# A change to a kernel

A Trainium2 kernel in raw Bass. Each change is traced through the code before it is run; then its result is given, and at the end why.

## The inputs

From the reference program:

~~~python
D_MODEL = 1024
BATCH = 1
SEQ = 256
DEPTH = 1
RWKV_WIDTH = D_MODEL // 2
RWKV_HEAD = 64
RWKV_HEADS = RWKV_WIDTH // RWKV_HEAD
DECAY_RANK = 64
AAA_RANK = 64
GATE_RANK = 128
RWKV_SPLITS = (RWKV_WIDTH, 2 * RWKV_WIDTH, 3 * RWKV_WIDTH,
               3 * RWKV_WIDTH + DECAY_RANK, 3 * RWKV_WIDTH + DECAY_RANK + AAA_RANK)
N_RWKV_COLS = 3 * RWKV_WIDTH + DECAY_RANK + AAA_RANK + GATE_RANK
LNX_EPS = 64e-5
S5_WIDTH = D_MODEL // 2
S5_GROUP = 16
S5_GROUPS = S5_WIDTH // S5_GROUP
S5_STATE = 64
STEP_MIN = 1e-3
STEP_MAX = 1e-1
N_IN_COLS = N_RWKV_COLS + S5_WIDTH + 2 * D_MODEL
D_FF = 256 * ((8 * D_MODEL // 3 + 255) // 256)
CONV_WIDTH = 3
NORM_EPS = 1e-6
DEPTH_2 = 2
CTX_LEN = 256
GRID_W = 64
GLA_HEADS = 4
GLA_KEY = D_MODEL // 2
GLA_VAL = D_MODEL
GLA_DK = GLA_KEY // GLA_HEADS
GLA_DV = GLA_VAL // GLA_HEADS
GLA_GATE_RANK = 16
GLA_TAU = 16.0
GLA_CHUNK = 64
MLA_HEADS = D_MODEL // 128
MLA_Q_RANK = 3 * D_MODEL // 8
MLA_KV_RANK = D_MODEL // 4
MLA_NOPE = 128
def setup_inputs(seed=0):
    out = dict(first_inputs(seed))
    for name, value in second_inputs(seed + 1).items():
        if name != "x":
            out[name + "_2"] = value
    return out
def setup_inputs(seed=0):
    import zlib
    import numpy as np
    out = dict(_drawn_inputs(seed))
    spreads = {}
    factors = {'b_gate': 8.0,
     'rwkv_w2': 8.0,
     'rwkv_lnx_b': 4.528,
     's5_a_re': 8.0,
     's5_b_glu': 8.0,
     'ffn_conv_b': 3.477,
     'ctx_2': 8.0,
     'c_ctx_2': 8.0,
     'b_ada_2': 6.305,
     'b_in_2': 8.0,
     'gla_wa_f_2': 8.0,
     'gla_ba_f_2': 44.443,
     'gla_wa_b_2': 8.0,
     'gla_ba_b_2': 33.67,
     'gla_norm_g_2': 8.0,
     'mla_q_norm_2': 8.0,
     'mla_kv_norm_2': 8.0,
     'mla_wuq_2': 8.0,
     'mla_wukv_2': 6.327,
     'mla_wo_2': 6.447,
     'conv_dw_2': 2.856,
     'conv_db_2': 8.0,
     'conv_ln_g_2': 35.404,
     'conv_ln_b_2': 64.0,
     'ffn_db_2': 8.0}
    for name, (base, spread) in spreads.items():
        noise = np.random.default_rng([zlib.crc32(name.encode()), seed]).standard_normal(out[name].shape)
        drawn = base * np.exp(spread * noise) if base else spread * noise
        out[name] = __import__('jax').numpy.asarray(drawn.astype(out[name].dtype))
    for name, factor in factors.items():
        out[name] = (out[name] * factor).astype(out[name].dtype)
    return out
~~~

## The kernel

This version passes the check below. Parts that the changes do not touch are left out, as marked.

~~~python
from contextlib import ExitStack
import numpy as np
import concourse.bass as bass
from concourse import mybir
P = 128
F32 = mybir.dt.float32
U32 = mybir.dt.uint32
ALU = mybir.AluOpType
ACT = mybir.ActivationFunctionType
AX_X = mybir.AxisListType.X
D = 1024
DT = D // P
# ... lines 13 to 34 left out
IN0 = dict(q=0, k=512, v=1024, r=2048, f=3072, b=3088, cq=3104, ckv=3488, kr=3744, ca=3808, cg=4832, gate=5856)
# ... lines 36 to 38 left out
ADA_OUT_2 = 2
ADA_HEADS = (2, 5)
BLOCKED = ('f1', 'l0', 'l1')
# ... lines 42 to 48 stand in the diff
BANKS = 8
ADA = 6 * D // 512
CONDW = 32 + 2 * (ADA - 1)
# ... lines 52 to 57 left out
def special_cols():
    t = {}
    t["lr"] = ([IN0["f"] + i for i in range(16)] + [-1] * 16 + [IN0["b"] + i for i in range(16)] + [-1] * 16
               + [IN0["kr"] + i for i in range(64)])
# ... lines 62 to 67 left out
def shape_tables():
# ... lines 69 to 99 left out
    part = np.zeros((P, P))
# ... lines 101 to 106 left out
TWO_ROPE = TWO_MASK + 2 * LEVELS * HALF
TWO_TURN = TWO_ROPE + 2 * TX
TWO_COLS = TWO_TURN + 2 * P
# ... lines 110 to 151 left out
        self.tag, self.l, self.up, self.down, self.hn, self.src, self.ready = tag, l, up, down, n // 2, src, ready
        self.z, self.zz, self.u, self.turns, self.down_turns, self.wsum, self.part = z, zz, u, turns, down_turns, wsum, part
# ... lines 154 to 163 left out
        self.tag, self.hn, self.tile, self.wide, self.turns = tag, hn, tile, wide, turns
# ... lines 165 to 170 left out
        self.hn, self.wsum, self.part, self.seq = hn, wsum, part, seq
    def before(self, key, back=1):
# ... lines 173 to 177 left out
    def step(self, name=None):
        self.n += 1
        if name is not None:
            self.table[name] = (self.sem, self.n)
        return 1
def build(nc, t_in, out, known):
    table, stream, slab_last, job_of, slab_at = {}, [], {}, {}, {}
    ctx = ExitStack()
    with ctx:
        total = 53200
        sb = ctx.enter_context(nc.sbuf_tensor("sb", [P, total], F32))
        ps = ctx.enter_context(nc.psum_tensor("ps", [P, BANKS, 512], F32))
        sem = lambda n: ctx.enter_context(nc.semaphore(n))
        vector_steps, scalar_steps, pool_steps = sem("vector_steps"), sem("scalar_steps"), sem("pool_steps")
# ... lines 192 to 219 left out
        eps_col = alloc(4)
# ... lines 221 to 224 left out
        def pc(key, i=0, n=1):
            c = PCOL[(key, i)] if (key, i) in PCOL else PCOL[key + (i,)]
            return par[:, c:c + n]
        pe = act = ve = po = None
        names = dict(loaded, V=vector_steps, A=scalar_steps, G=pool_steps, T=tensor_jobs)
        T, A, V, G = (Steps(x, table) for x in "TAVG")
# ... lines 231 to 234 left out
        def at(step):
            return step_of(step)[1]
# ... lines 237 to 312 left out
        two = alloc(TWO_COLS)
# ... lines 314 to 328 left out
        S = alloc(2, GH, GDV)
        O = alloc(8, 512)
        rg = alloc(8, 512)
        tile_decay = alloc(6, GH)
        lr = alloc(512)
# ... lines 334 to 349 left out
        cq = alloc(3, 512)
        ckv = alloc(2, 512)
        krT = alloc(512)
# ... lines 353 to 361 left out
        sqm = alloc(3, 512)
        rsm = alloc(512)
        smx = alloc(PRS, 4)
        krs = alloc(TX)
        gtm = alloc(2, 512)
# ... lines 367 to 380 left out
        down2, wsum2, part2 = alloc(3 * (FT // 2) * TX), [alloc(3, 4, P) for _ in range(2)], alloc(4 * TX)
# ... lines 382 to 384 left out
        z2 = [alloc(2, 2, TX + 2) for _ in range(2)]
        zb2 = [alloc(2, 512) for _ in range(2)]
# ... lines 387 to 396 left out
        in_src, in_pairs, out_src, gate_src, out_pairs, conv_src, mix_src, mix_pairs = [], [], [], [], [], [], [], []
        for l, w in enumerate((512, TX)):
# ... lines 399 to 401 left out
            gate_src.append(Source(("gate0", l), w // 2, lambda k: H[:, k, :], H, turns_at(e_top + 7168, w // 2)))
# ... lines 403 to 406 left out
            mix_src.append(Source(("mix", l), w // 2, lambda k: Y[:, k, :], Y, turns_at(after_gct, w // 2)))
            mix_pairs.append(Pairs(w // 2, sums_at(b2_mark + 8960), parts_at(b2_mark + 8960 + 3072, w // 2),
# ... lines 409 to 415 stand in the diff
        assert gla_top <= total, gla_top
        rwv = lambda i: rk[:, i * RT:(i + 1) * RT, :]
# ... lines 418 to 420 left out
        def open_job(key, hold=False):
            while jobs[0] % BANKS in held:
                jobs[0] += 1
            b = jobs[0] % BANKS
            jobs[0] += 1
            if hold:
                held.add(b)
            if b in bank_job:
                pe.wait_ge(*step_of(("free", bank_job[b])))
            bank_job[b] = key
            job_of[key] = b
            return ps[:, b, :]
        open_slabs = []
        def close_job(key):
            for s in open_slabs:
                slab_last[s] = ("job", key)
            open_slabs.clear()
            return T.step(("job", key))
# ... lines 439 to 496 left out
        def t_up_blocks(f, m):
            key, hn = f.key(m), f.hn
            src = lambda r, c: lambda k: f.src[:, 4 * r + k, f.cols(c)]
            turn = lambda i: lambda k: f.turns[:, i, k, :]
            a11, a12 = block_row((key, 1), f.up, f.l, 0, 4, m * P)
            b = open_job((key, "b"))[:, 0:hn]
            part_product(b, a11, src(0, 0), True).then_inc(tensor_jobs, T.step(("job", (key, "P1"))))
# ... lines 504 to 509 left out
            part_product(c, sums[0], turn(0), True).then_inc(tensor_jobs, T.step(("job", (key, "P5"))))
            pe.wait_ge(vector_steps, at(("S2", key)))
            pe.wait_ge(scalar_steps, at(("P1", key)))
            part_product(b, sums[1], turn(1), False).then_inc(tensor_jobs, T.step(("job", (key, "P6"))))
            a = open_job((key, "a"))[:, 0:hn]
            part_product(a, a12, src(1, 0), True).then_inc(tensor_jobs, T.step(("job", (key, "a"))))
            pe.wait_ge(vector_steps, at(("S3", key)))
            pe.wait_ge(scalar_steps, at(("P6", key)))
            part_product(b, a21, turn(2), False).then_inc(tensor_jobs, T.step(("job", (key, "P7"))))
            pe.wait_ge(vector_steps, at(("S4", key)))
            pe.wait_ge(scalar_steps, at(("P5", key)))
            part_product(c, sums[2], src(1, 1), False).then_inc(tensor_jobs, T.step(("job", (key, "c"))))
# ... lines 522 to 539 left out
            act.wait_ge(tensor_jobs, at(("job", (key, name))))
# ... lines 541 to 545 left out
            act.wait_ge(tensor_jobs, at(("job", (key, "b"))))
# ... lines 547 to 554 left out
            ve.wait_ge(tensor_jobs, at(("job", (key, "a"))))
# ... lines 556 to 559 left out
            ve.wait_ge(tensor_jobs, at(("job", (key, "c"))))
# ... lines 561 to 570 left out
        def t_pair(g, key, s, name, l, c1, c2, ready=None, first=False, product=part_product):
            hn, x = g.hn, g.seq.index(key) % 2
            src = lambda r, c: lambda k: s.block(r, c, k)
            turn = lambda i: lambda k: s.turns[:, i, k, :]
# ... lines 575 to 578 left out
            product(b, a11, src(0, 0), True).then_inc(tensor_jobs, T.step(("job", (key, "P1"))))
# ... lines 580 to 585 left out
            product(c, sums[0], turn(0), True).then_inc(tensor_jobs, T.step(("job", (key, "P5"))))
            pe.wait_ge(vector_steps, at(("S2", key)))
            pe.wait_ge(scalar_steps, at(("P1", key)))
            product(b, sums[1], turn(1), False).then_inc(tensor_jobs, T.step(("job", (key, "P6"))))
            a = open_job((key, "a"))[:, 0:hn]
            product(a, a12, src(1, 0), True).then_inc(tensor_jobs, T.step(("job", (key, "a"))))
            pe.wait_ge(vector_steps, at(("S3", key)))
            pe.wait_ge(scalar_steps, at(("P6", key)))
            product(b, a21, turn(2), False).then_inc(tensor_jobs, T.step(("job", (key, "P7"))))
            pe.wait_ge(vector_steps, at(("S4", key)))
            pe.wait_ge(scalar_steps, at(("P5", key)))
            product(c, sums[2], src(1, 1), False).then_inc(tensor_jobs, T.step(("job", (key, "c"))))
# ... lines 598 to 611 left out
        def pair_sums(g, i):
            if i < len(g.seq):
                v_block_sums(g.seq[i], g.wsum[i % 2], ("job", (g.seq[i - 2], "b")) if i >= 2 else None)
        def a_pair_part(g, key, i, scale=1.0, bias=None):
            name, bk, read = UP_PARTS[i]
            old = g.before(key)
            act.wait_ge(tensor_jobs, at(("job", (key, name))))
            if old is not None:
                act.wait_ge(vector_steps, at((read, old)))
            src, dst = bank((key, bk))[:, 0:g.hn], g.part[:, i, :]
            if bias is None and scale == 1.0:
                act.copy(dst, src).then_inc(scalar_steps, A.step((name, key)))
            elif bias is None:
                act.activation(dst, src, ACT.Identity, scale=scale).then_inc(scalar_steps, A.step((name, key)))
            else:
                act.activation(dst, src, ACT.Identity, bias=bias, scale=scale).then_inc(scalar_steps, A.step((name, key)))
        def v_pair_parts(g, key, dst, scale=1.0, view=lambda x: x, then=None):
            for name, m, c, part_, job, bk in (("C11", 0, 0, 0, "a", "a"), ("C22", 1, 1, 1, None, None), ("C12", 0, 1, 2, "c", "c")):
                if job is None:
                    ve.wait_ge(scalar_steps, at(("P7", key)))
                    ve.tensor_tensor(dst(m, c), view(g.part[:, 1, :]), view(g.part[:, 3, :]), ALU.add).then_inc(vector_steps, V.step((name, key)))
                else:
                    ve.wait_ge(scalar_steps, at(("P1" if part_ == 0 else "P6", key)))
                    ve.wait_ge(tensor_jobs, at(("job", (key, job))))
                    src = view(bank((key, bk))[:, 0:g.hn])
                    if scale == 1.0:
                        ve.tensor_tensor(dst(m, c), view(g.part[:, part_, :]), src, ALU.add).then_inc(vector_steps, V.step((name, key)))
                    else:
                        ve.scalar_tensor_tensor(out=dst(m, c), in0=src, scalar=scale, in1=view(g.part[:, part_, :]),
                                                op0=ALU.mult, op1=ALU.add).then_inc(vector_steps, V.step((name, key)))
                    table[("free", (key, bk))] = table[(name, key)]
                if then is not None:
                    then(m, c)
        def t_down_blocks(f, p):
            o, hn = {}, f.hn
            for j, (k0, half) in enumerate(DOWN):
# ... lines 648 to 652 left out
                turn = lambda i: lambda k: f.down_turns[:, i, 4 * j + k, :]
# ... lines 654 to 669 left out
                        ins.then_inc(tensor_jobs, T.step(("job", (f.tag, "dn", p, bk))))
# ... lines 671 to 685 left out
        def v_down_parts(f, p, dst, store=None, first_done=None):
# ... lines 687 to 694 left out
                ve.wait_ge(tensor_jobs, at(("job", key)))
                return bank(key)[:, x * f.hn:(x + 1) * f.hn]
            def done(bk):
# ... lines 698 to 723 left out
        def project(key, name, l, ms, kt, rhs, n, ready=None):
            o = open_job(key)
            for i, c in enumerate(ms):
                for k in range(kt):
                    if ready is not None and i == 0:
                        pe.wait_ge(*step_of(ready(k)))
                    w = tile(name, l, k * P, c)
                    ins = pe.matmul(o[:, i * n:(i + 1) * n], w, rhs(k), start=(k == 0), stop=(k == kt - 1))
                    slab_done(ins, i == len(ms) - 1 and k == kt - 1)
            ins.then_inc(tensor_jobs, close_job(key))
# ... lines 734 to 743 left out
                            ins.then_inc(tensor_jobs, T.step(("job", key)) if j < len(jobs_) - 1 else close_job(key))
# ... lines 745 to 754 left out
                        ins.then_inc(tensor_jobs, T.step(("job", key)) if j < len(jobs_) - 1 else close_job(key))
        def bank(key):
            return ps[:, job_of[key], :]
        def ones_sum(key, src, kt, n, stat="ones"):
            o = open_job(key)
            for k in range(kt):
                ins = pe.matmul(o[:, 0:n], C[stat], src(k), start=(k == 0), stop=(k == kt - 1))
            ins.then_inc(tensor_jobs, close_job(key))
# ... lines 763 to 768 left out
        def both_tables():
            act.add_instruction(mybir.InstLoadActFuncSet(name=nc.get_next_instruction_name(), engine=mybir.EngineType.Activation, act_func_set_id=LN_EXP_SET))
        def a_rstd(tag):
            both_tables()
            act.wait_ge(tensor_jobs, at(("job", (tag, "ms"))))
# ... lines 774 to 786 left out
        def v_norm(tag, src, dst, gain, resid=None):
# ... lines 788 to 806 left out
        def a_proj1(which, js):
            for j in js:
                dst = Ubr[:, 2 * j:2 * j + 2, :] if which == "u" else pj[:, 2 * j:2 * j + 2, 1:TX + 1]
                act.wait_ge(tensor_jobs, at(("job", (which, j))))
                act.copy(dst, bank((which, j)).rearrange("p (a b) -> p a b", b=TX)).then_inc(scalar_steps, A.step(("free", (which, j))))
        def a_gate1(j):
            act.wait_ge(tensor_jobs, at(("job", ("g", j))))
# ... lines 814 to 833 left out
                    act.wait_ge(tensor_jobs, at(("job", (n, j))))
# ... lines 835 to 838 left out
                act.wait_ge(tensor_jobs, at(("job", ("zg", j))))
# ... lines 840 to 849 left out
            act.wait_ge(tensor_jobs, at(("job", ("ss", 1))))
# ... lines 851 to 903 left out
                ve.wait_ge(tensor_jobs, at(("job", ("ss", j))))
# ... lines 905 to 933 left out
                ve.wait_ge(tensor_jobs, at(("job", ("bo", j))))
# ... lines 935 to 956 left out
                    act.wait_ge(tensor_jobs, at(("job", ("tr", n, tt))))
# ... lines 958 to 985 left out
                    ve.wait_ge(tensor_jobs, at(("job", ("gr", n, e))))
# ... lines 987 to 1021 left out
            act.wait_ge(tensor_jobs, at(("job", ("ch", s, e))))
# ... lines 1023 to 1026 left out
            ve.wait_ge(tensor_jobs, at(("job", ("ch", s, e))))
# ... lines 1028 to 1030 left out
                ve.tensor_tensor(flat(mats(e, res)), flat(mats(e, res)), o, ALU.add).then_inc(vector_steps, V.step(("free", ("ch", s, e))))
# ... lines 1032 to 1065 left out
                act.wait_ge(tensor_jobs, at(("job", ("w", e))))
# ... lines 1067 to 1070 left out
                act.wait_ge(tensor_jobs, at(("job", ("tat", q))))
# ... lines 1072 to 1076 left out
                act.wait_ge(tensor_jobs, at(("job", ("u0", e))))
# ... lines 1078 to 1130 left out
                    ve.wait_ge(tensor_jobs, at(("job", ("us", c))))
# ... lines 1132 to 1134 left out
                    ve.wait_ge(tensor_jobs, at(("job", ("su", c))))
# ... lines 1136 to 1146 left out
                act.wait_ge(tensor_jobs, at(("job", ("y", c))))
# ... lines 1148 to 1152 left out
                act.wait_ge(tensor_jobs, at(("job", ("yv", j))))
# ... lines 1154 to 1170 left out
                ve.wait_ge(tensor_jobs, at(("job", ("ym", j))))
# ... lines 1172 to 1197 left out
                ve.tensor_scalar(s["t0"], s["th"], 0.5, add, ALU.mult, ALU.add).then_inc(vector_steps, V.step())
# ... lines 1199 to 1210 left out
            ve.tensor_scalar(s["t0"], s["em"], -1.0, 1.0, ALU.mult, ALU.add).then_inc(vector_steps, V.step())
# ... lines 1212 to 1218 left out
            ve.tensor_tensor(s["t0"], s["s"], s["s"], ALU.mult).then_inc(vector_steps, V.step())
# ... lines 1220 to 1239 left out
            ve.tensor_tensor(s["t0"], s["t1"], ai, ALU.mult).then_inc(vector_steps, V.step())
# ... lines 1241 to 1270 left out
                ve.tensor_tensor(s["t0"], ph[:, k, 0, :], ph[:, k, 0, :], ALU.mult).then_inc(vector_steps, V.step())
# ... lines 1272 to 1277 left out
                ve.tensor_tensor(ph[:, k + 1, 0, :], s["t0"], s["t1"], ALU.subtract).then_inc(vector_steps, V.step("rot"))
# ... lines 1279 to 1307 left out
                act.wait_ge(tensor_jobs, at(("job", ("bt", g))))
# ... lines 1309 to 1314 left out
            ve.wait_ge(tensor_jobs, at(("job", ("bu", s))))
# ... lines 1316 to 1318 left out
            ve.tensor_tensor(fwd2, bu, sin, ALU.mult).then_inc(vector_steps, V.step(("free", ("bu", s))))
# ... lines 1320 to 1558 left out
        def hr(n):
            return lambda k: H[:, k, 0:n]
# ... lines 1561 to 1707 left out
            def step(i):
                cols = gate_tmp(ph)[:, i * w:(i + 1) * w]
                if i == 0:
                    both_tables()
                act.wait_ge(scalar_steps, A.n)
                act.activation(cols, cols, ACT.Exp, scale=-1.0).then_inc(scalar_steps, A.step())
                act.wait_ge(scalar_steps, A.n)
                act.activation(cols, cols, ACT.Ln, bias=eps_col[:, 2:3]).then_inc(scalar_steps, A.step(("lsg", l, ph)))
# ... lines 1716 to 2303 left out
        def v_gla_O(l, u, ph, i, d, tt):
            if needs(l, ph, i)[0]:
                for w in range(2):
                    ve.wait_ge(tensor_jobs, at(("job", ("O", l, u, w))))
                    dst = O[:, 4 * w:4 * w + 4, tt * P:(tt + 1) * P]
# ... lines 2309 to 2401 left out
        def a_branch_0(l, n):
# ... lines 2403 to 2406 left out
            for key in g.seq:
                kind, _, m = key
# ... lines 2409 to 2421 left out
        def a_first_gates(l, n):
            for m in range(2):
                act.wait_ge(tensor_jobs, at(("job", ("gt", l, 0, m))))
                act.activation(gate_pair[0][:, m, 0:n], bank(("gt", l, 0, m))[:, 0:n], ACT.Sigmoid,
                               bias=pc(("b_in", l, "gate"), m)).then_inc(scalar_steps, A.step(("free", ("gt", l, 0, m))))
            table[("gates", l, 0)] = table[("free", ("gt", l, 0, 1))]
        def a_gate_close(l, n, key):
            m, buf = key[2], gate_pair[key[2] // 2 % 2]
            act.wait_ge(vector_steps, at(("C12", key)))
            act.activation(buf[:, 0, 0:n], buf[:, 0, 0:n], ACT.Sigmoid, bias=pc(("b_in", l, "gate"), m)).then_inc(scalar_steps, A.step())
            act.activation(buf[:, 1, n // 2:n], buf[:, 1, n // 2:n], ACT.Sigmoid, bias=pc(("b_in", l, "gate"), m + 1)).then_inc(scalar_steps, A.step(("gates", l, m)))
        def v_branch_0(l, n):
            g, hn = out_pairs[l], n // 2
            for i, key in enumerate(g.seq):
# ... lines 2436 to 2438 left out
                kind, _, m = key
# ... lines 2440 to 2457 left out
        def a_gate(l, n, b, m, gbuf):
            act.wait_ge(tensor_jobs, at(("job", ("gt", l, b, m))))
            if m >= 2:
                act.wait_ge(vector_steps, at(("free", ("br2", l, b, m - 2))))
            act.activation(gbuf[:, m % 2, 0:n], bank(("gt", l, b, m))[:, 0:n], ACT.Sigmoid,
                                  bias=pc(("b_in", l, "gate"), b * DT + m)).then_inc(scalar_steps, A.step(("free", ("gt", l, b, m))))
# ... lines 2464 to 2466 left out
        def v_branch_c(l, n):
# ... lines 2468 to 2471 left out
            pair_sums(g, 0)
            v_branch(l, n, 2, gtc, gct, 2)
            for i, m in enumerate((2, 4, 6)):
                pair_sums(g, i + 1)
# ... lines 2476 to 2480 left out
                v_pair_parts(g, key, lambda e, c: gct[:, e, c * hn:(c + 1) * hn], then=gated)
# ... lines 2482 to 2487 left out
        def v_branch(l, n, b, gbuf, tbuf, stop=DT):
            for m in range(stop):
                g_ = gbuf[:, m if b == 2 else m % 2, 0:n]
                ve.wait_ge(scalar_steps, at(("free", ("gt", l, b, m))))
                ve.wait_ge(tensor_jobs, at(("job", ("br2", l, b, m))))
                if b == 0:
                    ve.tensor_tensor(Y[:, m, 0:n], bank(("br2", l, b, m))[:, 0:n], g_, ALU.mult).then_inc(vector_steps, V.step(("free", ("br2", l, b, m))))
                else:
                    ve.tensor_tensor(tbuf[:, m % 2, 0:n], bank(("br2", l, b, m))[:, 0:n], g_, ALU.mult).then_inc(vector_steps, V.step(("free", ("br2", l, b, m))))
# ... lines 2497 to 2517 stand in the diff
            ones_sum(("cqn", l), lambda k: sqm[:, k, 0:n], 3, n)
            t_glu(l, n, 1)
# ... lines 2520 to 2544 stand in the diff
            act.wait_ge(vector_steps, at(("C12", ("cqp", l, 0))))
            act.activation(sqm[:, :, 0:n], cq[:, :, 0:n], ACT.Square).then_inc(scalar_steps, A.step(("cqsq", l)))
            a_glu(l, n, 0)
            both_tables()
            act.wait_ge(tensor_jobs, at(("job", ("cqn", l))))
# ... lines 2550 to 2557 stand in the diff
            act.wait_ge(tensor_jobs, at(("job", ("ckvn", l))))
            act.wait_ge(vector_steps, at(("cqnorm", l)))
            act.activation(rsm, bank(("ckvn", l)), ACT.Ln, bias=eps_col[:, 0:1], scale=1.0 / 256).then_inc(scalar_steps, A.step(("free", ("ckvn", l))))
# ... lines 2561 to 2583 stand in the diff
        def rope(x, turned, key, name=None):
            cos, sin = two[:, TWO_ROPE:TWO_ROPE + TX], two[:, TWO_ROPE + TX:TWO_ROPE + 2 * TX]
            ve.wait_ge(tensor_jobs, at(("job", key)))
            ve.tensor_tensor(turned, bank(key)[:, 0:TX], sin, ALU.mult).then_inc(vector_steps, V.step(("free", key)))
            ve.tensor_tensor(x[:, 0:TX], x[:, 0:TX], cos, ALU.mult).then_inc(vector_steps, V.step())
# ... lines 2589 to 2633 stand in the diff
            project(("qn", l, hd), "mla_wuq_2", l, [hd * 192], 3, lambda k: cq[:, k, 0:n], n)
        def t_mla_kn(l, n, hd):
            project(("kn", l, hd), "mla_wukv_2", l, [hd * 256], 2, lambda k: ckv[:, k, :], 512)
        def t_mla_vh(l, n, hd):
            o = open_job(("vh", l, hd))
            for k in range(2):
                w = tile("mla_wukv_2", l, k * P, hd * 256 + P)
                for tt in range(4):
                    ins = pe.matmul(o[:, tt * P:(tt + 1) * P], ckv[:, k, tt * P:(tt + 1) * P], w, start=(k == 0 and tt == 0),
                                       stop=(k == 1), skip_group_check=True)
            ins.then_inc(tensor_jobs, close_job(("vh", l, hd)))
        def t_mla_qr(l, n, hd):
            if hd % 2 == 0:
                project(("qr", l, hd), "mla_wuq_2", l, [("qr", hd // 2)], 3, lambda k: cq[:, k, 0:n], n)
        def t_mla_qrs(l, n, hd):
            if hd % 2 == 0:
                t_turn(("qrs", l, hd), ("free", ("qr", l, hd)), qr[(hd // 2) % 2])
        def a_mla_qn(l, n, hd):
# ... lines 2652 to 2654 left out
            act.copy(qn[hd % 2][:, 0:n], bank(("qn", l, hd))[:, 0:n]).then_inc(scalar_steps, A.step(("free", ("qn", l, hd))))
        def a_mla_kn(l, n, hd):
            act.wait_ge(tensor_jobs, at(("job", ("kn", l, hd))))
            act.copy(kn[hd % 2], bank(("kn", l, hd))).then_inc(scalar_steps, A.step(("free", ("kn", l, hd))))
        def a_mla_vh(l, n, hd):
# ... lines 2660 to 2662 left out
            act.copy(flat(vh[hd % 2]), bank(("vh", l, hd))).then_inc(scalar_steps, A.step(("free", ("vh", l, hd))))
        def a_mla_qr(l, n, hd):
            if hd % 2 == 0:
# ... lines 2666 to 2668 left out
                act.copy(qr[(hd // 2) % 2][:, 0:n], bank(("qr", l, hd))[:, 0:n]).then_inc(scalar_steps, A.step(("free", ("qr", l, hd))))
# ... lines 2670 to 2674 left out
        def t_mla_scores(l, n, hd, qt, k0):
# ... lines 2676 to 2678 left out
            pe.wait_ge(vector_steps, at(("kr", l)))
# ... lines 2680 to 2746 left out
        def a_mla_o(l, n, hd):
            act.wait_ge(tensor_jobs, at(("job", ("mo", l, hd))))
            act.copy(mO[:, hd, 0:n], bank(("mo", l, hd))[:, 0:n]).then_inc(scalar_steps, A.step(("free", ("mo", l, hd))))
# ... lines 2750 to 2755 left out
            if n == 512:
                return {0: ("qr", "qn"), 1: ("kn",), 2: ("qrs", "vh"), 3: ()}[qt]
            return {0: ("qr", "qn"), 1: ("kn", "qrs", "vh")}[qt]
# ... lines 2759 to 2765 stand in the diff
            last = n // P - 1
            for hd in range(MH + 1):
                for qt, k0 in qtiles(n):
# ... lines 2769 to 2774 left out
                    if (hd, qt) in gates_at(n):
                        t_gate(l, n, 1, gates_at(n).index((hd, qt)))
# ... lines 2777 to 2779 left out
                    if old is not None and old[1] == 0 and old[0] >= 1:
                        t_mla_pv(l, n, old[0] - 1)
            t_mla_pv(l, n, MH - 1)
# ... lines 2783 to 2789 stand in the diff
            for hd in range(MH + 1):
                for qt, k0 in qtiles(n):
# ... lines 2792 to 2794 left out
                    if (hd, qt) in gates_at(n):
                        a_gate(l, n, 1, gates_at(n).index((hd, qt)), gtm)
# ... lines 2797 to 2800 left out
                    if hd < MH:
                        for w in next_parts(n, hd, qt):
# ... lines 2803 to 2812 stand in the diff
                        v_mla_max(l, n, hd, qt, k0)
                    old = later(n, hd, qt, 1)
# ... lines 2815 to 2818 left out
                    if hd < MH:
# ... lines 2820 to 2822 left out
                        v_taps(l, n, done, done + more)
                        done += more
# ... lines 2825 to 2829 left out
        def t_glu(l, n, m):
            project(("cg", l, m), "w_in_2", l, [IN0["cg"] + m * P], DT, hr(n), n)
            project(("ca", l, m), "w_in_2", l, [IN0["ca"] + m * P], DT, hr(n), n)
        def a_glu(l, n, m):
            act.wait_ge(tensor_jobs, at(("job", ("cg", l, m))))
            if m >= 2:
                act.wait_ge(vector_steps, at(("free", ("ca", l, m - 2))))
            act.activation(gtm[:, m % 2, 0:n], bank(("cg", l, m))[:, 0:n], ACT.Sigmoid, bias=pc(("b_in", l, "cg"), m)).then_inc(scalar_steps, A.step(("free", ("cg", l, m))))
        def a_glu_pair(l, n, m):
            act.wait_ge(vector_steps, at(("C12", ("up2", l, m))))
            act.activation(gtm[:, m % 2, 0:n], gtm[:, m % 2, 0:n], ACT.Sigmoid, bias=pc(("b_in", l, "cg"), m)).then_inc(scalar_steps, A.step(("glu", l, m)))
        def v_glu_close(l, m):
            key, hn = ("up2", l, m), glu_pairs[l].hn
            x = hc(m)[:, :, CPAD:CPAD + TX]
            o = [x[:, c, :] if l == 0 else x[:, 0, c * hn:(c + 1) * hn] for c in range(2)]
            ve.wait_ge(pool_steps, at(("hc0", l, m)))
            ve.wait_ge(scalar_steps, at(("glu", l, m)))
            ve.wait_ge(vector_steps, V.n)
            ve.scalar_tensor_tensor(out=o[1], in0=glu_pairs[l].part[:, 1, :], scalar=pc(("b_in", l, "ca"), m), in1=gtm[:, m % 2, hn:2 * hn],
                                    op0=ALU.add, op1=ALU.mult).then_inc(vector_steps, V.step(("ctx", key)))
            ve.wait_ge(tensor_jobs, at(("job", (key, "b"))))
            ve.scalar_tensor_tensor(out=o[0], in0=bank((key, "b"))[:, 0:hn], scalar=pc(("b_in", l, "ca"), m), in1=gtm[:, m % 2, 0:hn],
                                    op0=ALU.add, op1=ALU.mult).then_inc(vector_steps, V.step(("free", (key, "b"))))
            table[("C22", key)] = table[("ctx", key)]
        def v_glu(l, n, m):
            ve.wait_ge(pool_steps, at(("hc0", l, m)))
            ve.wait_ge(tensor_jobs, at(("job", ("ca", l, m))))
            ve.wait_ge(scalar_steps, at(("free", ("cg", l, m))))
            ve.scalar_tensor_tensor(out=hc(m)[:, 0:n // TX, CPAD:CPAD + TX],
                                            in0=bank(("ca", l, m))[:, 0:n].rearrange("p (a b) -> p a b", b=TX),
                                            scalar=pc(("b_in", l, "ca"), m),
                                            in1=gtm[:, m % 2, 0:n].rearrange("p (a b) -> p a b", b=TX),
                                            op0=ALU.add, op1=ALU.mult).then_inc(vector_steps, V.step(("free", ("ca", l, m))))
        def p_pads(l):
            po.wait_ge(vector_steps, at(("gla_unit", l, 7)))
            for m in range(DT):
                if m == CSLOT0 - 2:
                    po.wait_ge(vector_steps, at(("free", ("br2", l, 0, DT - 1))))
                po.memset(conv_slot[m + 2], 0.0).then_inc(pool_steps, G.step(("hc0", l, m)))
        def v_taps(l, n, a, b):
            for t in range(a, b):
                m, j = t // CW * 2, t % CW
                ve.wait_ge(vector_steps, V.n)
                for e in range(2):
                    o_ = acc(m + e)[:, 0:n].rearrange("p (a b) -> p a b", b=TX)
                    s_ = hc(m + e)[:, 0:n // TX, j:j + TX]
                    if j == 0:
                        ve.tensor_scalar(o_, s_, pc(("conv_dw", l, j), m + e), pc(("conv_db", l), m + e), ALU.mult, ALU.add).then_inc(vector_steps, V.step())
                    else:
                        ve.scalar_tensor_tensor(out=o_, in0=s_, scalar=pc(("conv_dw", l, j), m + e), in1=o_,
                                                        op0=ALU.mult, op1=ALU.add).then_inc(vector_steps, V.step(("dwc", l, m + e)))
# ... lines 2881 to 3387 left out
        def _(tensor):
# ... lines 3389 to 3446 left out
        def _(scalar):
# ... lines 3448 to 3498 left out
        def _(vector):
# ... lines 3500 to 3559 left out
        def _(gpsimd):
# ... lines 3561 to 3585 left out
        def _(sp):
# ... lines 3587 to 3601 left out
def _layout(inputs, stream):
# ... lines 3603 to 3610 left out
    one, two = shape_tables()
# ... lines 3612 to 3647 left out
    for i, t in enumerate(stream):
# ... lines 3649 to 3652 left out
        dst = w[i // SLAB, :, i % SLAB, :]
# ... lines 3654 to 3669 left out
def kernel(**inputs):
# ... lines 3671 to 3673 left out
    _, stream, table = make(new, {}, 1024)
    nc, stream, _ = make(new, table, len(stream) // SLAB)
# ... lines 3676 to 3679 left out
~~~

## The check

Each version is built for the chip and then run in the instruction-level simulator with its race detector on. The run must end, and the outputs must be finite and agree with the reference within bounds. A version can fail by a data race, a semaphore race, a deadlock, NaN or inf, wrong values, a read of memory that it has not written, or a refusal by the build. The simulator fills memory that was never written with NaN and refuses most reads of bytes that still belong to an earlier tile. The race detector takes semaphore waits and drains, with what follows from them, as order. Queue order serves between TensorE's matmuls and transposes, except in the row-tile case below; on another engine it does not order a compute instruction's write after an earlier compute instruction's read, whatever the distance. It also counts as data races, when nothing orders them, two engines on one PSUM bank and 32-partition quadrant, reads included; two matmuls from different row tiles of one tiling mode into one bank and quadrant; and two Pool instructions in which different Q7 cores both read or both write the same 16 partitions, the cores being counted from each operand's start partition. A wait on an engine's compute instruction covers its earlier compute instructions. Most reads of SBUF or PSUM bytes last written under another tensor's name are refused, padding included.

## Change 1, to the kernel above

~~~diff
--- before.py
+++ after.py
@@ -42,7 +42,6 @@
 DOWN = [(0, 4), (8, 4), (16, 3)]
 DOWN_BANKS = [("P1", "A", 0), ("P2", "A", 1), ("P6", "B", 0), ("P5", "B", 1), ("P3", "C", 0), ("P7", "D", 0), ("P4", "E", 0)]
 ADA_FFN1 = ()
-GLU_LAYERS = (0,)
 RING = 6
 WARM = 12
 SLAB = 8
@@ -409,7 +408,8 @@
                                    [("cp", l, m) for m in (2, 4, 6)] + [("wp", l, m) for m in (2, 4, 6)]))
         after_turns = e_top + 7168 + 16 * TX
         glu_pairs = [Pairs(w // 2, [area(a, 3, 4, P) for a in (e_top + 7168 - 4 * P - 3 * 4 * P, e_top - 896)], parts_at(after_turns, w // 2),
-                           [("cqp", l, 0)] + ([("ckvp", l, 0)] if l == 0 else []) + [("up2", l, m) for m in range(2, DT)])
+                           ([("up2", l, m) for m in range(6)] + [("cqp", l, 0), ("up2", l, 6), ("ckvp", l, 0), ("up2", l, 7)]) if l == 0
+                           else [("cqp", l, 0)] + [("up2", l, m) for m in range(2, DT)])
                      for l, w in enumerate((512, TX))]
         gate_pair = [area(e_top + 2048 + i * 1024, 1, 2, 512)[:, 0] for i in range(2)]
         assert s5_top <= total - 1024, (rw_top, s5_top)
@@ -2497,21 +2497,38 @@
                     ve.wait_ge(vector_steps, V.n)
                     ve.tensor_tensor(Y[:, m, 0:n], Y[:, m, 0:n], tbuf[:, m % 2, 0:n], ALU.add).then_inc(vector_steps, V.step(("Y", l, b, m)))
                 if b == 1:
-                    t0, step = (68, 7) if l == 0 else (88, 5)
+                    t0, step = (88, 5)
                     v_taps(l, n, min(t0 + step * m, 4 * CW), min(t0 + step * (m + 1), 4 * CW))
             ve.wait_ge(vector_steps, V.n)
+        def t_kr(l):
+            o = open_job(("kr", l))
+            turn = two[:, TWO_TURN:TWO_TURN + P]
+            pe.matmul(o, turn[64:128, :], lr[64:128, :], start=True, stop=True).then_inc(tensor_jobs, close_job(("kr", l)))
+        def t_mla_in_first(l, n):
+            g, s = glu_pairs[l], gate_src[l]
+            for key in g.seq:
+                kind, _, m = key
+                if kind == "up2":
+                    t_pair(g, key, s, "w_in_2", l, IN0["cg"] + m * P, IN0["ca"] + m * P)
+                    if m == 6:
+                        t_turn(("krs", l), ("free", ("kr", l)), krT)
+                        pe.wait_ge(scalar_steps, at(("cqsq", l)))
+                        ones_sum(("cqn", l), lambda k: sqm[:, k, 0:n], 3, n)
+                elif kind == "cqp":
+                    t_pair(g, key, s, "w_in_2", l, IN0["cq"], IN0["cq"] + P)
+                    project(("cq", l, 2), "w_in_2", l, [IN0["cq"] + 2 * P], DT, hr(n), n)
+                    t_kr(l)
+                else:
+                    t_pair(g, key, s, "w_in_2", l, IN0["ckv"], IN0["ckv"] + P)
+            pe.wait_ge(scalar_steps, at(("ckvsq", l)))
+            ones_sum(("ckvn", l), lambda k: sqm[:, k, :], 2, 512)
         def t_mla_in(l, n):
             g, s = glu_pairs[l], gate_src[l]
             t_pair(g, ("cqp", l, 0), s, "w_in_2", l, IN0["cq"], IN0["cq"] + P)
             project(("cq", l, 2), "w_in_2", l, [IN0["cq"] + 2 * P], DT, hr(n), n)
-            if l == 0:
-                t_pair(g, ("ckvp", l, 0), s, "w_in_2", l, IN0["ckv"], IN0["ckv"] + P)
-            else:
-                for m in range(2):
-                    project(("ckv", l, m), "w_in_2", l, [IN0["ckv"] + m * P], DT, hr(512), 512)
-            o = open_job(("kr", l))
-            turn = two[:, TWO_TURN:TWO_TURN + P]
-            pe.matmul(o, turn[64:128, :], lr[64:128, :], start=True, stop=True).then_inc(tensor_jobs, close_job(("kr", l)))
+            for m in range(2):
+                project(("ckv", l, m), "w_in_2", l, [IN0["ckv"] + m * P], DT, hr(512), 512)
+            t_kr(l)
             t_glu(l, n, 0)
             t_turn(("krs", l), ("free", ("kr", l)), krT)
             pe.wait_ge(scalar_steps, at(("cqsq", l)))
@@ -2520,25 +2537,77 @@
             pe.wait_ge(scalar_steps, at(("ckvsq", l)))
             ones_sum(("ckvn", l), lambda k: sqm[:, k, :], 2, 512)
             for m in range(2, DT):
-                if l in GLU_LAYERS:
-                    t_pair(g, ("up2", l, m), s, "w_in_2", l, IN0["cg"] + m * P, IN0["ca"] + m * P)
-                else:
-                    t_glu(l, n, m)
+                t_glu(l, n, m)
         def t_turn(key, ready, src):
             pe.wait_ge(scalar_steps, at(ready))
             o = open_job(key)
             pe.matmul(o[:, 0:TX], two[:, TWO_TURN + P:TWO_TURN + 2 * P], src[:, 0:TX], start=True, stop=True).then_inc(tensor_jobs, close_job(key))
+        def a_rms(key, width, n):
+            act.wait_ge(tensor_jobs, at(("job", key)))
+            act.activation(rsm[:, 0:n], bank(key)[:, 0:n], ACT.Ln, bias=eps_col[:, 0:1], scale=1.0 / width).then_inc(scalar_steps, A.step(("free", key)))
+        def a_rms_root(n, out):
+            act.wait_ge(scalar_steps, A.n)
+            act.activation(rsm[:, 0:n], rsm[:, 0:n], ACT.Exp, scale=-0.5).then_inc(scalar_steps, A.step(out))
+        def a_pair_closed(g, key, dst, b):
+            act.wait_ge(tensor_jobs, at(("job", (key, "b"))))
+            act.activation(dst[:, 1, 0:g.hn], bank((key, "b"))[:, 0:g.hn], ACT.Identity, bias=b).then_inc(scalar_steps, A.step(("free", (key, "b"))))
+        def a_mla_in_first(l, n):
+            g = glu_pairs[l]
+            act.wait_ge(vector_steps, at(("free", ("br2", l, 0, DT - 1))))
+            for m in range(6):
+                a_pair_part(g, ("up2", l, m), 0)
+                if m:
+                    a_glu_pair(l, n, m - 1)
+                for i in range(1, 4):
+                    a_pair_part(g, ("up2", l, m), i)
+            key = ("cqp", l, 0)
+            b = [pc(("b_in", l, "cq"), m) for m in range(2)]
+            a_pair_part(g, key, 0, bias=b[0])
+            a_glu_pair(l, n, 5)
+            a_pair_part(g, key, 1)
+            a_pair_part(g, key, 2, bias=b[0])
+            a_pair_part(g, key, 3, bias=b[1])
+            a_pair_closed(g, key, cq, b[1])
+            act.wait_ge(scalar_steps, A.n)
+            act.wait_ge(vector_steps, at(("C12", key)))
+            act.activation(sqm[:, 0:2, 0:n], cq[:, 0:2, 0:n], ACT.Square).then_inc(scalar_steps, A.step())
+            act.wait_ge(tensor_jobs, at(("job", ("cq", l, 2))))
+            act.activation(cq[:, 2, 0:n], bank(("cq", l, 2))[:, 0:n], ACT.Identity, bias=pc(("b_in", l, "cq"), 2)).then_inc(scalar_steps, A.step(("free", ("cq", l, 2))))
+            act.wait_ge(tensor_jobs, at(("job", ("kr", l))))
+            act.copy(krT, bank(("kr", l))).then_inc(scalar_steps, A.step(("free", ("kr", l))))
+            act.wait_ge(scalar_steps, at(("free", ("cq", l, 2))))
+            act.activation(sqm[:, 2, 0:n], cq[:, 2, 0:n], ACT.Square).then_inc(scalar_steps, A.step(("cqsq", l)))
+            for i in range(4):
+                a_pair_part(g, ("up2", l, 6), i)
+            key = ("ckvp", l, 0)
+            b = [pc(("b_in", l, "ckv"), m) for m in range(2)]
+            a_pair_part(g, key, 0, bias=b[0])
+            a_glu_pair(l, n, 6)
+            a_pair_part(g, key, 1)
+            both_tables()
+            a_rms(("cqn", l), 384, n)
+            a_pair_part(g, key, 2, bias=b[0])
+            a_rms_root(n, ("cqr", l))
+            a_pair_part(g, key, 3, bias=b[1])
+            a_pair_closed(g, key, ckv, b[1])
+            act.wait_ge(scalar_steps, A.n)
+            a_pair_part(g, ("up2", l, 7), 0)
+            act.wait_ge(vector_steps, at(("C12", key)))
+            act.activation(sqm[:, 0:2, :], ckv, ACT.Square).then_inc(scalar_steps, A.step(("ckvsq", l)))
+            for i in range(1, 4):
+                a_pair_part(g, ("up2", l, 7), i)
+            act.wait_ge(vector_steps, at(("cqnorm", l)))
+            a_rms(("ckvn", l), 256, 512)
+            a_rms_root(512, ("ckvr", l))
+            a_glu_pair(l, n, 7)
         def a_mla_in(l, n):
             act.wait_ge(vector_steps, at(("free", ("br2", l, 0, DT - 1))))
             a_mla_pair(l, ("cqp", l, 0), "cq", cq)
             act.wait_ge(tensor_jobs, at(("job", ("cq", l, 2))))
             act.activation(cq[:, 2, 0:n], bank(("cq", l, 2))[:, 0:n], ACT.Identity, bias=pc(("b_in", l, "cq"), 2)).then_inc(scalar_steps, A.step(("free", ("cq", l, 2))))
-            if l == 0:
-                a_mla_pair(l, ("ckvp", l, 0), "ckv", ckv)
-            else:
-                for m in range(2):
-                    act.wait_ge(tensor_jobs, at(("job", ("ckv", l, m))))
-                    act.activation(ckv[:, m, :], bank(("ckv", l, m)), ACT.Identity, bias=pc(("b_in", l, "ckv"), m)).then_inc(scalar_steps, A.step(("free", ("ckv", l, m))))
+            for m in range(2):
+                act.wait_ge(tensor_jobs, at(("job", ("ckv", l, m))))
+                act.activation(ckv[:, m, :], bank(("ckv", l, m)), ACT.Identity, bias=pc(("b_in", l, "ckv"), m)).then_inc(scalar_steps, A.step(("free", ("ckv", l, m))))
             act.wait_ge(tensor_jobs, at(("job", ("kr", l))))
             act.copy(krT, bank(("kr", l))).then_inc(scalar_steps, A.step(("free", ("kr", l))))
             act.wait_ge(scalar_steps, A.n)
@@ -2550,8 +2619,6 @@
             act.activation(rsm[:, 0:n], bank(("cqn", l))[:, 0:n], ACT.Ln, bias=eps_col[:, 0:1], scale=1.0 / 384).then_inc(scalar_steps, A.step(("free", ("cqn", l))))
             act.wait_ge(scalar_steps, A.n)
             act.activation(rsm[:, 0:n], rsm[:, 0:n], ACT.Exp, scale=-0.5).then_inc(scalar_steps, A.step(("cqr", l)))
-            if l == 0:
-                act.wait_ge(vector_steps, at(("C12", ("ckvp", l, 0))))
             act.activation(sqm[:, 0:2, :], ckv, ACT.Square).then_inc(scalar_steps, A.step(("ckvsq", l)))
             a_glu(l, n, 1)
             both_tables()
@@ -2561,23 +2628,13 @@
             act.wait_ge(scalar_steps, A.n)
             act.activation(rsm, rsm, ACT.Exp, scale=-0.5).then_inc(scalar_steps, A.step(("ckvr", l)))
             for m in range(2, DT):
-                if l in GLU_LAYERS:
-                    a_pair_part(glu_pairs[l], ("up2", l, m), 0)
-                    if m > 2:
-                        a_glu_pair(l, n, m - 1)
-                    for i in range(1, 4):
-                        a_pair_part(glu_pairs[l], ("up2", l, m), i)
-                else:
-                    a_glu(l, n, m)
-            if l in GLU_LAYERS:
-                a_glu_pair(l, n, DT - 1)
+                a_glu(l, n, m)
         def a_mla_pair(l, key, name, dst):
             g = glu_pairs[l]
             b = [pc(("b_in", l, name), m) for m in range(2)]
             for i, bias in enumerate((b[0], None, b[0], b[1])):
                 a_pair_part(g, key, i, bias=bias)
-            act.wait_ge(tensor_jobs, at(("job", (key, "b"))))
-            act.activation(dst[:, 1, 0:g.hn], bank((key, "b"))[:, 0:g.hn], ACT.Identity, bias=b[1]).then_inc(scalar_steps, A.step(("free", (key, "b"))))
+            a_pair_closed(g, key, dst, b[1])
         def v_mla_pair(l, key, dst):
             hn = glu_pairs[l].hn
             v_pair_parts(glu_pairs[l], key, lambda e, c: dst[:, e, c * hn:(c + 1) * hn])
@@ -2589,45 +2646,70 @@
             ve.wait_ge(vector_steps, V.n)
             ve.tensor_tensor(x[:, 0:TX], x[:, 0:TX], turned, ALU.add).then_inc(vector_steps, V.step(name))
             ve.wait_ge(vector_steps, V.n)
-        def v_mla_in(l, n):
-            if l == 0:
-                pair_sums(glu_pairs[l], 1)
-            v_mla_pair(l, ("cqp", l, 0), cq)
-            if l == 0:
-                v_mla_pair(l, ("ckvp", l, 0), ckv)
-            ve.wait_ge(scalar_steps, at(("free", ("kr", l))))
+        def v_kr_zero():
             for e in range(2):
                 ve.memset(kz[e][64 - 64 * e:128 - 64 * e, :], 0.0).then_inc(vector_steps, V.step())
+        def v_kr(l):
             rope(krT, krs, ("krs", l))
             for e in range(2):
                 ve.tensor_copy(kz[e][64 * e:64 * e + 64, :], krT[64 * e:64 * e + 64, :]).then_inc(vector_steps, V.step(("kr", l)))
-            v_glu(l, n, 0)
+        def v_cq_norm(l, n):
             ve.wait_ge(scalar_steps, at(("cqr", l)))
             for m in range(3):
                 ve.scalar_tensor_tensor(out=cq[:, m, 0:n], in0=cq[:, m, 0:n], scalar=pc(("mla_q_norm", l), m), in1=rsm[:, 0:n],
                                                 op0=ALU.mult, op1=ALU.mult).then_inc(vector_steps, V.step(("cqnorm", l)))
-            v_glu(l, n, 1)
-            if l in GLU_LAYERS:
-                pair_sums(glu_pairs[l], glu_pairs[l].seq.index(("up2", l, 2)))
+        def v_ckv_norm(l):
             ve.wait_ge(scalar_steps, at(("ckvr", l)))
             for m in range(2):
                 ve.scalar_tensor_tensor(out=ckv[:, m, :], in0=ckv[:, m, :], scalar=pc(("mla_kv_norm", l), m), in1=rsm,
                                                 op0=ALU.mult, op1=ALU.mult).then_inc(vector_steps, V.step(("ckvnorm", l)))
+        def v_up2_parts(l, n, m):
+            g, hn = glu_pairs[l], n // 2
+            v_pair_parts(g, ("up2", l, m), lambda e, c: gtm[:, m % 2, c * hn:(c + 1) * hn] if e == 0 else g.part[:, 1, :])
+        def v_mla_in_first(l, n):
+            g, done = glu_pairs[l], 0
+            for m in range(6):
+                pair_sums(g, m + 1)
+                if m:
+                    v_glu_close(l, m - 1)
+                if m >= 2:
+                    v_taps(l, n, done, done + 5)
+                    done += 5
+                v_up2_parts(l, n, m)
+            pair_sums(g, 7)
+            v_glu_close(l, 5)
+            v_taps(l, n, done, done + 4)
+            v_mla_pair(l, ("cqp", l, 0), cq)
+            v_kr_zero()
+            v_taps(l, n, done + 4, done + 9)
+            pair_sums(g, 8)
+            v_taps(l, n, done + 9, done + 13)
+            v_up2_parts(l, n, 6)
+            v_kr(l)
+            pair_sums(g, 9)
+            v_glu_close(l, 6)
+            v_taps(l, n, done + 13, done + 16)
+            v_mla_pair(l, ("ckvp", l, 0), ckv)
+            v_cq_norm(l, n)
+            v_taps(l, n, done + 16, done + 20)
+            v_up2_parts(l, n, 7)
+            v_ckv_norm(l)
+            v_glu_close(l, 7)
+            return done + 20
+        def v_mla_in(l, n):
+            v_mla_pair(l, ("cqp", l, 0), cq)
+            ve.wait_ge(scalar_steps, at(("free", ("kr", l))))
+            v_kr_zero()
+            v_kr(l)
+            v_glu(l, n, 0)
+            v_cq_norm(l, n)
+            v_glu(l, n, 1)
+            v_ckv_norm(l)
             for m in range(2, DT):
-                if l in GLU_LAYERS:
-                    g, key, hn = glu_pairs[l], ("up2", l, m), n // 2
-                    i = g.seq.index(key)
-                    pair_sums(g, i + 1)
-                    if m > 2:
-                        v_glu_close(l, m - 1)
-                        v_taps(l, n, 4 * (m - 3), 4 * (m - 2))
-                    v_pair_parts(g, key, lambda e, c: gtm[:, m % 2, c * hn:(c + 1) * hn] if e == 0 else g.part[:, 1, :])
-                else:
-                    v_glu(l, n, m)
-                    if m < DT - 1:
-                        v_taps(l, n, 8 * (m - 2), 8 * (m - 1))
-            if l in GLU_LAYERS:
-                v_glu_close(l, DT - 1)
+                v_glu(l, n, m)
+                if m < DT - 1:
+                    v_taps(l, n, 8 * (m - 2), 8 * (m - 1))
+            return 40
         def t_mla_qn(l, n, hd):
             pe.wait_ge(vector_steps, at(("ckvnorm", l)))
             pe.wait_ge(vector_steps, at(("cqnorm", l)))
@@ -2759,7 +2841,7 @@
         def gates_at(n):
             return [(MH - 1, 1), (MH, 0)] if n == 512 else [(MH - 1, 0), (MH, 0)]
         def t_mla(l, n):
-            t_mla_in(l, n)
+            (t_mla_in_first if l == 0 else t_mla_in)(l, n)
             parts = dict(qn=t_mla_qn, kn=t_mla_kn, vh=t_mla_vh, qr=t_mla_qr, qrs=t_mla_qrs)
             for w in ("qr", "qn", "kn", "qrs", "vh"):
                 parts[w](l, n, 0)
@@ -2783,7 +2865,7 @@
             t_gate(l, n, 1, 2)
             pe.wait_ge(scalar_steps, at(("free", ("mo", l, MH - 1))))
         def a_mla(l, n):
-            a_mla_in(l, n)
+            (a_mla_in_first if l == 0 else a_mla_in)(l, n)
             parts = dict(qn=a_mla_qn, kn=a_mla_kn, vh=a_mla_vh, qr=a_mla_qr, qrs=lambda *x: None)
             for w in ("qr", "qn", "kn", "vh"):
                 parts[w](l, n, 0)
@@ -2803,10 +2885,9 @@
                             parts[w](l, n, hd + 1)
             a_mla_o(l, n, MH - 1)
         def v_mla(l, n):
-            v_mla_in(l, n)
+            done = (v_mla_in_first if l == 0 else v_mla_in)(l, n)
             v_mla_head_in(l, n, 0)
             taps = 1 if l == 0 else 3
-            done = 20 if l == 0 else 40
             for hd in range(MH + 1):
                 for qt, k0 in qtiles(n):
                     if hd < MH:
~~~

### Trace

1. Hunks in order.
 - `GLU_LAYERS` is removed.
 - `glu_pairs[0].seq` becomes up2 0..5, cqp, up2 6, ckvp, up2 7. Layer 1 keeps its sequence.
 - `v_branch` taps start at 88 in steps of 5 for both layers.
 - `t_kr` is split out, and `t_mla_in_first` is added (PE, PSUM banks, `tensor_jobs`). `t_mla_in` is reduced to layer 1.
 - `a_rms`, `a_rms_root`, `a_pair_closed` and `a_mla_in_first` are added (`rsm`, `sqm`, `cq`, `ckv`, `krT`, `gtm`, `part`).
 - `v_kr_zero`, `v_kr`, `v_cq_norm`, `v_ckv_norm`, `v_up2_parts` and `v_mla_in_first` are added. The in-functions now return the tap count.
 - `t_mla`, `a_mla` and `v_mla` dispatch on the layer.

2. Tap count. In `v_mla_in_first`, m=2..5 run taps 0–20. The later calls cover 20–24, 24–29, 29–33, 33–36 and 36–40, and `return done + 20` gives 40. The old pair was start 20 and resume 68, a span of 48. The new pair is 40 and 88, also 48. Tap 0 needs hc(0) and hc(1): `v_glu_close(l, 1)` comes first at m=2, and `v_taps` opens with `ve.wait_ge(vector_steps, V.n)`. With the width implied by the old 68+7·8 = 124 = 4·CW, CW is 31. Tap 31 then reads hc(2) and hc(3), closed at m=3 and m=4. The count holds.

3. Pair buffers, first trips. ACT runs parts 0..3 of up2 0. It then runs part 0 of up2 1 and `a_glu_pair(0)`, which waits C12. Part 1 of up2 1 must not overwrite `part[:,1]` before the close of 0. `table[("C22", key)] = table[("ctx", key)]` makes that wait reach the close. V writes gtm slot m%2 again at m=2, after `v_glu_close(l, 1)`, whose `V.n` wait covers the reads in close 0. No conflict appears.

4. Could the banks deadlock? Relative job numbers, taking b, c, a per pair: up2 0..5 take 0–17, cqp 18–20, cq2 21, kr 22, up2 6 23–25, krs 26, cqn 27, ckvp 28–30, up2 7 31–33, ckvn 34, and the first qr 35. With no bank held, each waits for the job eight earlier.
 - So counted, job 20 waits 12 (close of 4), done in V's m=5 trip.
 - So counted, job 23 waits 15 (close of 5), which V does after `pair_sums(g, 7)`.
 - So counted, job 26 waits 18, freed by `a_pair_closed`.
 - So counted, job 31 waits 23 (close of 6), which needs `a_glu_pair(6)`. ACT issues that after part 0 of ckvp.
 - So counted, job 34 waits 26, freed in `rope`.
 No cycle in this count.

5. Could `pair_sums(g, 7)` wait for weights that the ring cannot hold? At that point V has waited for all of up2 5 except its last product, which waits for nothing more of V. Outstanding tiles are 16 for cqp, 8 for cq2 and 16 for up2 6. That is 40 tiles, or 5 slabs of 8, and 6 if misaligned. `RING = 6` holds them. `pair_sums(g, 8)` again spans 8+16+16 tiles. The ring does not block this order.

6. The rms chain. ACT writes `sqm[:, 0:2]` after `A.n` and C12 of cqp. It writes `sqm[:, 2]` after the free of cq2, and PE waits `cqsq`. The ckv square overwrites `sqm` only after `a_rms(("cqn", l), ...)` has waited for the PE job that read it. The second `a_rms` overwrites `rsm` after `act.wait_ge(vector_steps, at(("cqnorm", l)))`. `both_tables()` precedes the first Ln, and no Sigmoid falls before the last Exp. Sound.

7. Removed wait in the kr path: V no longer waits `("free", ("kr", l))` before touching `krT`. `rope` waits the krs job, and `t_turn` made PE wait that scalar step before krs, so the `krT` access is ordered transitively. The `kz` memset now runs ahead of the ckvp pair and without that wait. What else might share its bytes lies in lines left out.

8. Next, the consumers of normalized `cq`. After the in-function, `t_mla` runs `for w in ("qr", "qn", "kn", "qrs", "vh")`. The first is `t_mla_qr`, whose body is only `project(("qr", l, hd), "mla_wuq_2", ..., lambda k: cq[:, k, 0:n], n)`, with no `ready`. The waits on `ckvnorm` and `cqnorm` stand in `t_mla_qn`, which comes second. What orders qr(0) after `v_cq_norm`?

9. In the old layer 0, V ran the cq norm, then `v_glu(1)`, then `pair_sums` for up2 2. PE waited on those sums (`at(("S2", key))`), so every later PE instruction followed `cqnorm`. In layer 1, late `t_glu` banks wait on `v_glu` frees that V issues after the norm. Both orders were implicit.

10. In the new layer 0, V's order is: `pair_sums(g, 9)`, close 6, taps, `v_mla_pair` of ckvp, `v_cq_norm`, taps, parts of up2 7, `v_ckv_norm`, close 7. PE's last waits before qr(0) are these:
 - S sums of up2 7, issued at `pair_sums(g, 9)`, before the norm.
 - Scalar P1, P6, P5 and P7 of up2 7. ACT had waited C11, C12 and C22 of ckvp for those, all before the norm.
 - `ckvsq`, for which ACT waited C12 of ckvp, before the norm.
 - Banks 31, 32, 33 and 34, with no bank held: close 6, C12 and C11 of up2 6, and the krs free, all before the norm.
 - Bank 35 for qr, with no bank held: the free of cqn, an ACT step that precedes the norm itself.
 ACT's own `cqnorm` wait comes after part 3 of up2 7, and PE waits on no ACT step that late before qr(0).

11. Could a held bank or the weight wait close it? One held bank would make job 35 wait an ACT free of ckvp's b, still earlier. The body of `tile` is left out. Ring reuse rests on PE jobs and on sums that V issued before the norm, so nothing printed carries `cqnorm`.

12. The access pair is therefore the V in-place write `cq[:, m, 0:n]` in `v_cq_norm` against the PE moving-operand read of `cq[:, k, 0:n]` in qr(0). The engines are independent processors joined only through semaphores, as the Trainium skill's big-picture page says. Even if V usually finishes during up2 7, no wait records it, and a race detector built on waits reports it.

13. Ranking. The missing order at qr(0) in layer 0 exists on every schedule. The shared-byte question for `kz` and the accumulator slots rests on unseen lines and weighs little. No deadlock was found ahead of it. The forecast is a data race on `cq` between VectorE and TensorE.

Verdict before the run: it fails with a data race (chance of passing: 8 in 100).

### Result

The version failed with a data race.

~~~text
RaceCondition: Single-core race (core 0)
READ(sb) without proper synchronization with prior op WRITE(sb) which is DVE instruction #1412, but this READ is only synchronized with DVE instructions through #1411.
Prior Instruction I-18648 : DVE TensorScalarPtr wait:S[scalar_steps]>=643 out=[dt.float32@sb_set+26484:[[53200, 128], [1, 512]]] in=[dt.float32@sb_set+26484:[[53200, 128], [1, 512]], dt.float32@sb_set+6536:[[53200, 128], [1, 1]], dt.float32@sb_set+46452:[[53200, 128], [1, 512]]] op0=AluOpType.mult reverse0=False op1=AluOpType.mult reverse1=False apply_transpose=False is_tensor_scalar_addr=False is_scalar_tensor_tensor=True is_tensor_tensor_scan=False negate_second_output=False  update:S[vector_steps]++1
Current Instruction I-5595 :  PE Matmult wait:S[slab_loaded4]>=704 out=[dt.float32@ps_set:[[4096, 128], [1, 512]]] in=[dt.float32@sb_set+26484:[[53200, 128], [1, 512]], dt.float32@sb_set+4096:[[53200, 128], [1, 128]]] start_tensor_calc=True stop_tensor_calc=False tile_size=(128, 128) tile_position=(0, 0) 
~~~

## Trying a fix

Step 12 found it, on the orders of steps 8 to 11. DVE #1412 is `v_cq_norm`'s first write, over `cq[:, 0]` at 26484, after the wait scalar_steps>=643. The PE Matmult reading 26484 is the first of `t_mla_qr`, ordered only through #1411. It needs its own `cqnorm` wait.

~~~diff
--- before.py
+++ after.py
@@ -2727,4 +2727,5 @@
         def t_mla_qr(l, n, hd):
             if hd % 2 == 0:
+                pe.wait_ge(vector_steps, at(("cqnorm", l)))
                 project(("qr", l, hd), "mla_wuq_2", l, [("qr", hd // 2)], 3, lambda k: cq[:, k, 0:n], n)
         def t_mla_qrs(l, n, hd):
~~~

`cqnorm` names the last of the three norm steps, so the wait covers every column block that qr reads, in both layers. It cannot deadlock: the norm needs `cqr`, which rests on PE's earlier cqn job, and V's work before it needs only jobs PE has already issued. No step or bank is added. The remaining risk is a hidden race in left-out areas, such as the moved `kz` memset or the accumulators that forty taps reach. Chance of passing: 82 in 100.

The patched version passed the check.

The run confirms the missing order at `t_mla_qr`, and that no race or deadlock that the checker sees lay behind it; it was not run on a chip. The patch cures the fault. It gives up only qr(0) starting before the cq norm ends. For later heads the wait is already met, and the `cqnorm` wait in `t_mla_qn` is now redundant. The end of `t_mla_in_first` would also do.

## Why change 1 failed

Engines synchronize only through semaphores: the Trainium skill's big-picture page states this, and it decides the case.

The late wait also stood in the passing kernel. There, layer 0's `pair_sums` for up2 2 came after the norm, so PE's S waits carried it. The change put all of layer 0's pair sums ahead of the norm.

A chip could therefore read unnormalized `cq`. How often it would do so was not measured.

The trace in hindsight. The forecast was right, and steps 8 to 10 and 12 decided it, with the correct cause.

One aside in step 11 is wrong: ACT frees ckvp's b in `a_pair_closed`, after it frees cqn in `a_rms`, so that free is later and not "still earlier". It waits for nothing of the norm, so the conclusion stands. Recounted: taps end at 40, cqp takes jobs 18 to 20, and qr is job 35.

Step 2 (the value of `CW`), step 5 (slab order), step 10 (which parts `UP_PARTS` names) and step 11 (held banks, `tile`) leaned on left-out lines. The message settles step 11: nothing unseen carried `cqnorm`. The patched version keeps the order of steps 4 and 5 and the `kz` memset of step 7, and it passed, so those doubts close for the checker.

To carry over. When a change moves work ahead of a producer on one engine, find the first reader of each produced buffer on every other engine. Check that a wait at or before that reader covers the producer, directly or through another engine, since a wait in a later reader may only have worked through an unrelated handshake.
